# A change to a kernel

A Trainium2 kernel in raw Bass. Each change is traced through the code before it is run; then its result is given, and at the end why.

## The inputs

From the reference program:

~~~python
D_MODEL = 1024
BATCH = 1
SEQ = 512
DEPTH = 1
CHUNK = 64
GROUP_W = 512
N_GROUPS = 3
D_MIX = N_GROUPS * GROUP_W
H_A = 4
DH_A = GROUP_W // H_A
CONV_K = 4
POOL_WINDOWS = (2, 4, 8, 16)
N_POOL = len(POOL_WINDOWS)
DC_B = GROUP_W // N_POOL
H_C = 4
DH_C = GROUP_W // H_C
N_MEM = 256
EPS = 1e-6
_SIZES = (2 * GROUP_W, GROUP_W, GROUP_W, GROUP_W, 2 * H_A, GROUP_W, GROUP_W, GROUP_W, GROUP_W)
N_IN = sum(_SIZES)
_OFFS = tuple(int(v) for v in np.cumsum(_SIZES)[:-1])
SG_CHUNK = 128
SG_WIDTH = D_MODEL
SG_GROUPS = 8
SG_GROUP_DIM = SG_WIDTH // SG_GROUPS
GLA_HEADS = 4
GLA_KEY_DIM = D_MODEL // 2
GLA_VAL_DIM = D_MODEL
GLA_HEAD_K = GLA_KEY_DIM // GLA_HEADS
GLA_HEAD_V = GLA_VAL_DIM // GLA_HEADS
GLA_GATE_RANK = 16
GLA_GATE_TEMP = 16.0
GLA_CHUNK = 64
D_FF = 4 * D_MODEL
LN_EPS = 1e-5
DEEPNORM_ALPHA = (2.0 * DEPTH) ** 0.25
DEEPNORM_BETA = (8.0 * DEPTH) ** -0.25
D_IN = sum(SPLITS)
SPLIT_POINTS = [int(s) for s in np.cumsum(SPLITS)[:-1]]
def setup_inputs(seed=0):
    out = dict(first_inputs(seed))
    for name, value in second_inputs(seed + 1).items():
        if name != "x":
            out[name + "_2"] = value
    return out
def setup_inputs(seed=0):
    import zlib
    import numpy as np
    out = dict(_drawn_inputs(seed))
    spreads = {}
    factors = {'conv_b': 8.0,
     'mem_norm_g': 8.0,
     'b_in_2': 6.169,
     'sg_ln_g_2': 53.465,
     'sg_ln_b_2': 200.0,
     'sg_b_s_2': 6.223,
     'gla_w_gate2_2': 3.219,
     'gla_b_gate_2': 7.963,
     'gla_norm_g_2': 6.806,
     'ln1_b_2': 2.818,
     'ln2_b_2': 2.738,
     'pool_scale': 2.736,
     'mlstm_norm_g': 2.744}
    for name, (base, spread) in spreads.items():
        noise = np.random.default_rng([zlib.crc32(name.encode()), seed]).standard_normal(out[name].shape)
        drawn = base * np.exp(spread * noise) if base else spread * noise
        out[name] = __import__('jax').numpy.asarray(drawn.astype(out[name].dtype))
    for name, factor in factors.items():
        out[name] = (out[name] * factor).astype(out[name].dtype)
    return out
~~~

## The kernel

This version passes the check below. Parts that the changes do not touch are left out, as marked.

~~~python
import numpy as np
P = 128
S = 512
D = 1024
TT = S // P
KC = D // P
NMEM = 256
MT = NMEM // P
H = 4
GW = 512
RMS_EPS = 1e-6
LN_EPS = 1e-5
SCALE = float(P) ** -0.5
ALPHA = 2.0 ** 0.25
TEMP = 16
THIN = 16
STACK = 6 * THIN
# ... lines 18 to 20 left out
K1 = 1024
DV = 256
WARM_UP = 18
PAD = 8
# ... lines 25 to 27 left out
M1, M5, M6, M4, M3, M7, M2 = range(7)
# ... lines 29 to 36 left out
LN2_ORDER = (2, 3, 0, 1)
# ... lines 38 to 41 left out
def block_list(a):
# ... lines 43 to 67 left out
    low = 5 * D
    fm("q2", w_in2, 2 * D, D // 2)
    fm("k2", w_in2, 2 * D + D // 2, D // 2)
    tm("a_v", w_in2, D, D, (0, 1))
    fm("a_u", w_in2, 0, D)
    fm("g_a", w_in2, low + 16, D)
    fm("r", w_in2, 4 * D, D)
    fm("g_b", w_in2, low + 16 + D, D)
    fm("ff1", w_ff1, 0, 256)
    return blocks
def two_blocks(nc, a, out, x1_spill, m_spill, s_spill):
# ... lines 79 to 89 left out
    for n, (_, name, _) in enumerate(blocks):
# ... lines 91 to 96 left out
    def at(name, shape, offset, dt=f32):
        return nc.alloc_sbuf_tensor_at(name, shape, dt, offset=offset)
    def place(name, shape, dt=f32, size=4):
        n = int(np.prod(shape[1:])) * size
        t = at(name, shape, top[0], dt)
        top[0] += (n + 31) // 32 * 32
        return t
    RAW = [place(f"w_raw{i}", [P, 2048]) for i in range(2)]
    WH = [place(f"w_hi{i}", [P, 2048], f32r) for i in range(2)]
    WL = [place(f"w_lo{i}", [P, 2048], f32r) for i in range(2)]
    XS = top[0]
    top[0] += 32 * K1
    TURNED = top[0]
    TH = place("act_t_hi", [P, KC, S], f32r)
    TL = place("act_t_lo", [P, KC, S], f32r)
    A = top[0]
    top[0] += 88 * K1 + 64
    IDENT = place("ident", [P, P])
    TRIU = place("triu", [P, P])
    ONES = place("ones", [P, P])
    ROWS = place("reversed_rows", [P, 1], mybir.dt.uint32)
    VC = place("vector_columns_sb", [P, P + 2 + H + 2 * KC])
    THIN_RAW = place("thin_w_raw", [P, KC, THIN])
# ... lines 120 to 122 left out
    PINV = place("pool_edge", [P, 4, 16])
    NHALF = place("minus_half", [P, H])
    SSQ = place("mean_squares", [P, 16])
    RST = place("rstd", [P, 16])
    RTMP = place("rstd_tmp", [P, H])
    G8 = place("gates", [P, TT, 2 * H])
    LF = place("log_f", [P, TT, H])
    GT1 = place("gate_tmp", [P, TT, H])
    GG = place("i_minus_F", [P, TT, H])
    FS = place("F", [P, TT, H])
    FLOOR = place("den_floor", [P, TT, H])
    RDEN_PLACE = top[0]
    RDEN = place("den", [P, TT])
    NMR = at("minus_mean_times_rstd", [P, TT], RDEN_PLACE)
    SMX_PLACE = top[0]
    SMX = place("neg_max", [P, H])
    LNE = at("ln_epsilon", [P, 1], SMX_PLACE)
# ... lines 140 to 145 stand in the diff
    WL.append(at("w_lo2", [P, 2048], A + 48 * K1, f32r))
    WH.append(at("w_hi3_first", [P, 2048], TURNED, f32r))
    WL.append(at("w_lo3_first", [P, 2048], TURNED + 8 * K1, f32r))
# ... lines 149 to 153 left out
    MEM = at("mem", [P, MT, D], A + 32 * K1)
# ... lines 155 to 168 left out
    EE = at("decay", [P, H * S], XS)
# ... lines 170 to 172 left out
    QEC = at("q_decayed_right_halves", [P, H * S // 2], XS + 8 * K1)
    KE = at("k_decayed", [P, H * S], XS + 16 * K1)
    KEP = at("k_decayed_left_halves", [P, H * S // 2], XS + 16 * K1)
# ... lines 176 to 180 left out
    QKL = at("decayed_products", [P, H * S // 2], XS + 16 * K1)
# ... lines 182 to 184 left out
    SC = at("gla_scores", [P, H * TT, P], XS + 24 * K1)
    SCL = at("gla_scores_lo", [P, H, TT, P], XS + 24 * K1, f32r)
    RES = at("residual", [P, TT, D], A)
    XN = at("x_normed", [P, TT, D], A + 16 * K1)
    Y = at("y", [P, 12, S], A + 16 * K1)
# ... lines 190 to 200 left out
    XR = [[at(f"x_t_raw{u}{m}", [P, KC, 256], o + 8 * K1 * m) for m in range(2)] for u, o in enumerate((A + 16 * K1, A))]
    VOR = [at(f"w_vo_sums{i}", [P, 2048], o) for i, o in
           enumerate((A + 80 * K1 + 64, A + 32 * K1, A + 56 * K1, A + 64 * K1))]
    YOR = [at(f"w_out_sums{i}", [P, 2048], o) for i, o in enumerate((A + 56 * K1, A + 72 * K1))]
    VM_RAW = at("w_raw_vm0", [P, 2048], A + 64 * K1 + 64)
    VO0 = [at(f"w_vo_first_{s}", [P, 2048], XS + 8 * K1 * i, f32r) for i, s in enumerate(("hi", "lo"))]
    VOH, VOL = ([at(f"x_t_sum{i}_{s}", [P, 4, 256], o, f32r) for i, o in enumerate(places)]
                for s, places in (("hi", (XS, XS + 8 * K1, A + 76 * K1, A + 80 * K1)),
                                  ("lo", (XS + 4 * K1, XS + 12 * K1, XS + 12 * K1, A + 84 * K1))))
    FG = at("final_g_all", [P, D], A + 80 * K1 + 64)
    WG2 = at("w_gate2_repeated", [STACK, S], A + 84 * K1 + 64)
    PROB = [at(f"probs{i}", [P, H, NMEM], A + 56 * K1 + 4 * K1 * i) for i in range(2)]
    UP = at("u_padded", [P, 4, PAD + S], A + 40 * K1)
    PW = [at(f"pool_sum{i}", [P, PAD + S], A + 49 * K1 + 2560 * i) for i in range(2)]
    POOLW = at("pool_w_sb", [P, 4, P], A + 64 * K1)
    POOLWL = at("pool_w_lo", [P, 4, P], A + 64 * K1, f32r)
    POOLWH = at("pool_w_hi", [P, 4, P], A + 66 * K1, f32r)
# ... lines 218 to 223 stand in the diff
    K2 = at("k2", [P, H * S], A + 24 * K1)
    CUM = at("cum", [P, H * S], A + 32 * K1)
    V2 = at("v2", [P, TT, D], A + 40 * K1)
    V2H = at("v2_hi", [P, TT, D], A + 16 * K1, f32r)
    V2L = at("v2_lo", [P, TT, D], A + 40 * K1, f32r)
    SCH = at("gla_scores_hi", [P, H, TT, P], A + 32 * K1, f32r)
    VH = at("v_hat", [P, TT, D], A + 56 * K1)
    R = at("r_silu", [P, KC, S], A + 56 * K1)
    BV = at("b_v_all", [P, D], A + 72 * K1)
    WST = at("w_s_t", [P, 8, P], A + 72 * K1)
    BAV = at("b_av_all", [P, D], A + 76 * K1)
    BS = at("b_s_all", [P, 8, P], A + 76 * K1)
    ALT = at("a_low_t_hi_lo_hi", [STACK, S], A + 86 * K1 + 64, f32r)
    WG2S = at("w_gate2_hi_hi_lo", [STACK, S], A + 32 * K1, f32r)
    SGG = at("sg_g_all", [P, D], A + 80 * K1)
    SGB = at("sg_b_all", [P, D], A + 84 * K1)
    STATE = at("gla_state", [P, H, 256], A + 80 * K1)
    OJ = at("gla_o", [P, D], A + 84 * K1)
    L1G = at("ln1_g_all", [P, D], A + 72 * K1)
# ... lines 243 to 248 left out
    OLEFT = (XS, TURNED, TURNED + 8 * K1, TURNED + 16 * K1, XS + 24 * K1, A + 24 * K1)
    OLH, OLL = ([at(f"m_left{i}_{s}", [P, 4, 256], o + d, f32r) for i, o in enumerate(OLEFT)] for s, d in (("hi", 0), ("lo", 4 * K1)))
    OSUM = at("m_sum", [P, 4, 256], TURNED + 24 * K1)
# ... lines 252 to 257 left out
    UPH = [at(f"w_ff1_hi{i}", [P, 4, 256], o, f32r) for i, o in
           enumerate((base + 16 * K1, base + 20 * K1, base + 24 * K1, base + 28 * K1, A + 80 * K1))]
    UPL = [at(f"w_ff1_lo{i}", [P, 4, 256], o, f32r) for i, o in
           enumerate((base + 32 * K1, base + 36 * K1, base + 40 * K1, base + 44 * K1, A + 84 * K1))]
    S2 = at("hidden_sum_2", [P, QUADS, 4, 256], XS + 16 * K1)
    L2G = at("ln2_g_all", [P, D], XS + 16 * K1)
    L2B = at("ln2_b_all", [P, D], XS + 20 * K1)
    MH = [WH[0], at("w_hi3", [P, 2048], XS, f32r), WH[1]]
    ML_ = [WL[0], at("w_lo3", [P, 2048], XS + 8 * K1, f32r), WL[1]]
    MRAW = [at("w_raw2", [P, 2048], TURNED), RAW[0], RAW[1], at("w_raw3", [P, 2048], TURNED + 8 * K1)]
    MX = [TURNED + 16 * K1, A + 80 * K1, TURNED + 24 * K1, XS + 24 * K1]
    MXH = [at(f"hidden_hi{i}", [P, 4, 256], o, f32r)[:, :, :] for i, o in enumerate(MX)]
    MXL = [at(f"hidden_lo{i}", [P, 4, 256], o + 4 * K1, f32r)[:, :, :] for i, o in enumerate(MX)]
# ... lines 271 to 275 left out
    C_NORM, C_MEMN, C_CW, C_CB, C_MN, C_PS = 0, 8, 16, 48, 56, 60
# ... lines 277 to 281 left out
    with ctx:
        bank = [ctx.enter_context(nc.psum_tensor(f"bank{b}", [P, 512], f32)) for b in range(8)]
        def sem(name):
            return ctx.enter_context(nc.semaphore(name))
# ... lines 286 to 301 left out
        x_hi, x_lo = sem("x_hi_done"), sem("x_lo_done")
        bank_full = [sem(f"bank_full{b}") for b in range(8)]
        bank_free = [sem(f"bank_free{b}") for b in range(8)]
# ... lines 305 to 311 stand in the diff
                                                        ("poolw", "bv", "ws_and_bs", "sg", "w_vm0", "ln"))
        m_spilled, x1_spilled, x1_back, stored = (sem(s) for s in ("m_spilled", "x1_spilled", "x1_back", "stored"))
        ones_set, zeros_set, masks_set = (sem(s) for s in ("ones_set", "zeros_set", "masks_set"))
        squared, rstd_done = sem("squares_summed"), sem("rstd_done")
# ... lines 316 to 323 left out
        pooled, yb_done, x1_done = sem("pooled"), sem("yb_done"), sem("x1_done")
        lg_min, lg_softplus = sem("logit_min"), sem("logit_softplus")
# ... lines 326 to 333 stand in the diff
        vo_sum, vo_left_hi, vo_left_lo = (sem("x_t_sums" + s) for s in ("", "_hi", "_lo"))
# ... lines 335 to 340 stand in the diff
        turn, uses, block_done = {}, [0] * 8, {}
        def full(eng, key):
            b, u = turn[key]
            eng.wait_ge(bank_full[b], u + 1)
            return bank[b]
        def free(ins, key):
            ins.then_inc(bank_free[turn[key][0]], 1)
        def drained(eng, key):
            b, u = turn[key]
            eng.wait_ge(bank_free[b], u + 1)
# ... lines 351 to 366 left out
        WO_LEFT = (M1, M2, M5, "m0", "m1", M3, M6, M7, M4)
# ... lines 368 to 380 left out
        VO_AFTER = {GATES: (M1,), GATES + 1: (M2, M5), GATES + 2: (M3, M6), GATES + 3: (M7, M4),
# ... lines 382 to 393 left out
        def left_of(i, s):
            if i == M6:
                return S2[:, s, :, :]
            m, k = {M1: (0, 0), M5: (1, 0), M4: (1, 1), M3: (0, 0), M7: (1, 1), M2: (0, 1)}[i]
# ... lines 398 to 400 left out
        vo_w = [w.rearrange("(k c p) (n f) -> k n p c f", p=P, k=2, n=2)
                for w in (a["w_in"][0][:, 2 * GW:4 * GW], a["w_in_2"][0][:, 3 * D:4 * D])]
# ... lines 403 to 499 left out
        def _(pe):
# ... lines 501 to 533 left out
            def vo_product(i, between=None):
# ... lines 535 to 542 left out
                if m == M2: pe.wait_ge(vo_copied, 8 * u + 6)
# ... lines 544 to 707 left out
            def mlstm_sums(h):
                for b in (2, 3, 4):
                    drained(pe, ("ms", h, b))
                if h == 0:
                    for i in (M2, M7, M4):
# ... lines 713 to 761 left out
            def gate_logits():
                drained(pe, "thin_low")
                pe.wait_ge(gate2_lo, 1)
                for h in range(H):
                    dst = take(4 + h, ("lg", h))
                    give(pe.matmul(dst[:, :], WG2S[:, tile_of(h)], ALT[:, :], start=True, stop=True), ("lg", h))
# ... lines 768 to 772 left out
            def gla_pairs(level, half):
# ... lines 774 to 780 left out
                dst = take(6 + half, ("lv", level, half))
                for i in range(TT):
                    c = (half * TT + i) * P
# ... lines 784 to 790 stand in the diff
                if j == 0:
                    for h in range(H):
                        drained(pe, ("kdT", h))
                    pe.wait_ge(qcum_done, 1)
# ... lines 795 to 828 left out
            def turn_row(name, done, j):
                pe.wait_ge(done, j + 1)
                for i in range(2):
                    turn_four(lambda c: RES[:, j, tile_of(4 * i + c)], (2 if name == "x1T" else 6) + i, (name, j, i))
# ... lines 833 to 856 left out
            def w_out_products():
# ... lines 858 to 863 left out
                wo_done[M2] = wo_product(1, block_w[WO + 1], 2, onto=(vo_copied, 7))
# ... lines 865 to 1062 left out
        def _(act):
            links = [0]
            def link(ins):
                links[0] += 1
                ins.then_inc(act_chain, 1)
                act.wait_ge(act_chain, links[0])
# ... lines 1069 to 1107 left out
            def vo_first_copies():
                act.wait_ge(vo_first, 2)
                for t in range(2):
                    b = bank[VO_BANK[M1] + t]
                    act.activation(V[:, 2 + t, :, 0:P], quarters(b[:, :]), ACT.Copy).then_inc(vo_copied, 1)
                    act.activation(O[:, t, :], b[:, :], ACT.Copy, scale=-1.0).then_inc(vo_copied, 1)
                    act.activation(O[:, 2 + t, :], b[:, :], ACT.Copy, scale=-1.0).then_inc(vo_copied, 1)
# ... lines 1115 to 1140 left out
            def mean_squares(dst, src, c, before=0):
                if before:
                    act.wait_ge(squared, before)
                act.activation(dst, src, ACT.Square, scale=1 / 32, accum_out=SSQ[:, c:c + 1]).then_inc(squared, 1)
            def gates_softplus():
# ... lines 1146 to 1148 left out
                act.activation(GT1[:, :, :], GT1[:, :, :], ACT.Ln, bias=1.0).then_inc(softplus_done, 1)
            def mem_values_scaled():
                for j in range(MT):
                    drained(act, ("tm", first["vm"], j))
                    act.wait_ge(rstd_done, TT + j + 1)
                    act.activation(VM[:, j, :], VM[:, j, :], ACT.Copy, scale=RST[:, j:j + 1]).then_inc(vm_scaled, 1)
            def den_floor():
                drained(act, "m_columns")
                act.activation(FLOOR[:, :, :], FLOOR[:, :, :], ACT.Exp, scale=-1.0).then_inc(floor_done, 1)
# ... lines 1158 to 1162 left out
            def mlstm_exp(h):
                act.wait_ge(ml_arg, h + 1)
                act.activation(PP[h % 2][:, :], PP[h % 2][:, :], ACT.Exp, scale=-1.0).then_inc(ml_exp, 1)
            def softmax_exp(j):
                act.wait_ge(max_done, j + 1)
                for h in range(H):
                    b = full(act, ("cs", j, h // 2))
                    ins = act.activation(PROB[j % 2][:, h, :], b[:, (h % 2) * NMEM:(h % 2 + 1) * NMEM], ACT.Exp,
                                         bias=SMX[:, h:h + 1], scale=SCALE, accum_out=SSUM[:, h:h + 1])
# ... lines 1172 to 1180 left out
            def logits_softplus():
                for f, kw in ((ACT.Abs, None), (ACT.Exp, {"scale": -1.0}), (ACT.Ln, {"bias": 1.0})):
                    for h in range(H):
# ... lines 1184 to 1186 left out
                        ins = act.activation(b[:, :], b[:, :], f, **(kw or {"bias": col(C_GATE2 + h)}))
                        if f == ACT.Ln:
                            ins.then_inc(lg_softplus, 1)
                    if f != ACT.Ln:
                        link(ins)
# ... lines 1192 to 1198 left out
            def level_exp(l):
                act.wait_ge(lv_arg, 2 * (l + 1))
                act.activation(EE[:, :], EE[:, :], ACT.Exp, scale=1 / TEMP).then_inc(lv_exp, 1)
# ... lines 1202 to 1204 left out
            def squares_o(j):
                if j:
                    full(act, ("oT", j - 1, 1))
                for h in range(H):
                    b = full(act, ("o2", j, h // 2))
                    act.activation(OJ[:, h * DV:h * DV + DV], b[:, (h % 2) * DV:(h % 2 + 1) * DV], ACT.Square,
                                   scale=1 / 16, accum_out=SSQ[:, 10 + h:11 + h]).then_inc(squared, 1)
# ... lines 1212 to 1215 left out
            def x_chunks_hi(n):
                for c in TURN_X[n]:
                    b = full(act, ("xT", c))
                    act.activation(TH[:, c, :], b[:, :], ACT.Copy, scale=col(C_NORM + c)).then_inc(t_hi, 1)
            def side(n):
                if n in (1, 2):
                    for j in (2 * n - 2, 2 * n - 1):
                        act.wait_ge(x_in[j], 16)
                        mean_squares(XN[:, j, :], RES[:, j, :], MT + j)
                if n in (2, first["u"]):
                    i = 0 if n == 2 else 1
                    act.wait_ge(thin_in, 16 * (i + 1))
                    w = THIN_W[i][:, :, :, 0:THIN]
# ... lines 1229 to 1235 stand in the diff
                    link(act.activation(q, q, ACT.Copy, scale=SCALE))
                if n == GATES:
# ... lines 1238 to 1271 left out
                if n == LV + 2 * LEVELS - 5:
                    for half in range(2): last_level_hi(half)
# ... lines 1274 to 1286 stand in the diff
                    for h in range(H):
                        b = full(act, ("kdT", h))
                        act.activation(KDTH[:, h, :, :], quarters(b[:, :]), ACT.Copy).then_inc(split_hi, 1)
# ... lines 1290 to 1305 left out
            def drain(n):
# ... lines 1307 to 1316 left out
                if name in ("q", "k"):
                    c0 = 4 if name == "k" else 0
                    for key, c in fm:
                        b = full(act, key)
                        act.activation(QK[:, c0 + c, :], b[:, :], ACT.Identity, bias=col(C_CB + c0 + c),
                                       scale=col(C_CW + 24 + c0 + c)).then_inc(conv_first, 1)
# ... lines 1323 to 1326 left out
                to = {"u": lambda c: UP[:, c, PAD:PAD + S], "z_a": lambda c: Y[:, c, :],
                      "z_b": lambda c: Y[:, 4 + c, :], "z_c": lambda c: Y[:, 8 + c, :]}.get(name)
                if to:
                    if n == ML:
                        act.wait_ge(vo_left_lo, len(VO_LEFT))
                    for key, c in fm:
                        b = full(act, key)
                        free(act.activation(to(c), b[:, :], ACT.Silu if name[0] == "z" else ACT.Copy), key)
                        if name == "u" and c == 2: pooled_hi(1)
                        if name == "z_b" and c == 0: pooled_hi(3)
                if name in ("q2", "k2"):
                    for key, c in fm:
                        b = full(act, key)
                        if name == "q2":
                            ins = act.activation(Q2[:, c * S:c * S + S], b[:, :], ACT.Identity, bias=col(C_B2 + 16 + c), scale=SCALE)
                        else:
                            ins = act.activation(K2[:, c * S:c * S + S], b[:, :], ACT.Identity, bias=col(C_B2 + 20 + c))
# ... lines 1344 to 1349 left out
                if name in ("a_u", "g_a", "r", "g_b"):
                    for key, c in fm:
                        b = full(act, key)
                        if name == "a_u":
                            free(act.activation(U[:, c, :], b[:, :], ACT.Gelu_apprx_tanh, bias=col(C_B2 + c)), key)
                        if name == "g_a":
                            act.activation(b[:, :], b[:, :], ACT.Sigmoid, bias=col(C_B2G + c)).then_inc(ga_sig, 1)
# ... lines 1357 to 1360 left out
                        if name == "g_b":
                            act.activation(b[:, :], b[:, :], ACT.Sigmoid, bias=col(C_B2G + 8 + c)).then_inc(gb_sig, 1)
# ... lines 1363 to 1389 left out
            def w_out2_operands():
# ... lines 1391 to 1402 left out
                act.activation(WL[4][:, :], WH[4][:, :].bitcast(f32), ACT.Copy, scale=-1.0).then_inc(w2_hi, 1)
# ... lines 1404 to 1407 left out
                act.activation(W2L[:, :], W2H[:, :].bitcast(f32), ACT.Copy, scale=-1.0).then_inc(w2_hi, 1)
# ... lines 1409 to 1417 left out
            def h1_normed(j):
                act.wait_ge(centered, j + 1)
                act.activation(RES[:, j, :], RES[:, j, :], ACT.Identity, bias=NMR[:, j:j + 1],
                               scale=RST[:, j:j + 1]).then_inc(h1_done, 1)
# ... lines 1422 to 1485 left out
            def mem_chunks_hi(c0, c1, s):
                act.wait_ge(memt_in[s], 16)
                for c in range(c0, c1):
                    act.activation(MEMH[:, c, :], MEMT[:, c, :], ACT.Copy, scale=col(C_MEMN + c)).then_inc(t_hi, 1)
# ... lines 1490 to 1536 left out
            def right_hi(p):
                i, s = divmod(p, QUADS)
                if i in (M1, M3, M2):
                    act.wait_ge(quad_raw[s], 16 * (VO_LOADS[s] + 1 + (M1, M3, M2).index(i)))
# ... lines 1541 to 1570 left out
            def square_sum(q, r):
                act.wait_ge(ff1_relu, 3 * (q - 1) + r + 1)
                f = ff1_quadrant(q, *((0, 0), (1, 1), (0, 1))[r])
                act.activation(f, f, ACT.Square).then_inc(f1_done, 1)
            def square_last(q):
                act.wait_ge(last_relu, q)
                f = ff1_quadrant(q, 1, 0)
                act.activation(f, f, ACT.Square).then_inc(f1_done, 1)
# ... lines 1579 to 1614 left out
            square_sum(PAIRS - 1, 2)
            for p in range(2, PRODUCTS):
# ... lines 1617 to 1625 stand in the diff
            def link(ins):
                links[0] += 1
                ins.then_inc(dve_chain, 1)
                dve.wait_ge(dve_chain, links[0])
# ... lines 1630 to 1819 left out
            def mlstm_out(h):
# ... lines 1821 to 1842 left out
                dve.wait_ge(rstd_done, MT + TT + h + 1)
# ... lines 1844 to 1942 left out
            def products(h):
# ... lines 1944 to 1953 left out
                dve.tensor_tensor(QKP[:, :], Q2[:, c], K2[:, c], ALU.mult).then_inc(lv_qk, 1)
# ... lines 1955 to 1957 left out
            def last_level_products():
                half, left, right, view = level_views(LEVELS - 1)
                dve.wait_ge(lv_exp, LEVELS)
                to = [t[:, :].rearrange("p (b t) -> p b t", t=half) for t in (QEC, QKL)]
                dve.tensor_tensor(to[0], view(Q2)[:, :, right], view(EE)[:, :, right], ALU.mult).then_inc(lv_qk, 1)
                dve.tensor_tensor(to[1], view(K2)[:, :, left], view(EE)[:, :, left], ALU.mult).then_inc(lv_qk, 1)
# ... lines 1964 to 1971 left out
            def level_operands(l):
# ... lines 1973 to 1978 left out
                dve.tensor_tensor(QEC[:, :].rearrange("p (b t) -> p b t", t=half), view(Q2)[:, :, right], view(EE)[:, :, right],
                                  ALU.mult).then_inc(lv_qk, 1)
                keys, decays = (t[:, :].rearrange("p (c r b t) -> p r c b t", r=2, b=P // (2 * half), t=2 * half)[:, :, :, :, left]
                                for t in (K2, EE))
                to = KEP[:, :].rearrange("p (c b t) -> p c b t", b=P // (2 * half), t=2 * half)
                dve.tensor_tensor(to[:, :, :, left], keys[:, 0], decays[:, 0], ALU.mult).then_inc(lv_qk, 1)
                dve.tensor_tensor(to[:, :, ::-1, 2 * half - 1:half - 1:-1], keys[:, 1], decays[:, 1], ALU.mult).then_inc(lv_qk, 1)
            def diagonal_merge(h):
# ... lines 1987 to 1991 left out
                to = SC[:, h * TT:h * TT + TT, :].rearrange("p (c r) t -> p c (r t)", r=2)
                free(dve.copy_predicated(to, mask, b[:, :].rearrange("p (c t) -> p c t", c=TT // 2)), ("lv", -1, h))
            def level_merge(l, pair):
# ... lines 1995 to 2005 left out
                to = tiles.rearrange("p c t -> p (c t)").rearrange("p (c b t) -> p c b t", c=TT, t=2 * half)[:, :, :, right]
                mask = MASK[:, l, :].rearrange("p (b t) -> p b t", t=2 * half)[:, :, right]
# ... lines 2008 to 2014 stand in the diff
                cum = CUM[:, :].rearrange("p (c t) -> p c t", t=P)
# ... lines 2016 to 2023 stand in the diff
                dve.wait_ge(chunk_hi, 2 * j + 2)
                lower(SCL[:, :, j, :], scores_of(j), SCH[:, :, j, :]).then_inc(chunk_lo, 1)
# ... lines 2026 to 2031 left out
            def gla_norm(j):
                dve.wait_ge(rstd_done, MT + TT + H + TT + TT + j + 1)
                for i in range(2):
                    b = full(dve, ("o2", j, i))
                    free(dve.tensor_tensor(OJ[:, 512 * i:512 * i + 512].rearrange("p (a b) -> p a b", a=2),
                                           b[:, :].rearrange("p (a b) -> p a b", a=2),
# ... lines 2038 to 2044 stand in the diff
                        if j == 0:
                            ins = dve.tensor_copy(STATE[:, h, :], src)
                        else:
# ... lines 2048 to 2068 left out
            def half_stats(src, j, i):
                return dve.bn_stats(BN[:, j, i, :], src[:, j, 512 * i:512 * i + 512])
            def mean_var(j):
                return dve.bn_aggr(MV[:, j, :], BN[:, j, :, :].rearrange("p a b -> p (a b)"))
            def v_norm(j):
                dve.wait_ge(av_gelu, TT + j + 1)
                half_stats(VH, j, 0)
                link(half_stats(VH, j, 1))
                mean_var(j).then_inc(ln_var, 1)
                dve.wait_ge(sg_in, 32)
                dve.wait_ge(ln_var, j + 1)
                dve.scalar_tensor_tensor(VH[:, j, :], VH[:, j, :], MV[:, j, 0:1], SGG[:, :], ALU.subtract,
                                         ALU.mult).then_inc(v_centered, 1)
                dve.wait_ge(v_centered, j + 1)
                dve.wait_ge(rstd_done, MT + TT + H + TT + j + 1)
                dve.scalar_tensor_tensor(VH[:, j, :], VH[:, j, :], RST[:, j:j + 1], SGB[:, :], ALU.mult,
# ... lines 2085 to 2091 left out
            def sg_gate(i):
                if i == 0:
                    dve.wait_ge(ws_in, 32)
                for g in (2 * i, 2 * i + 1):
                    drained(dve, fm_key("a_u", g))
                    b = full(dve, ("sg", g))
                    link(dve.tensor_tensor(quarters(b[:, :]), quarters(b[:, :]),
# ... lines 2099 to 2105 left out
            def side(n):
                if n in (1, 2):
                    for j in (2 * n - 2, 2 * n - 1):
                        dve.wait_ge(rstd_done, j + 1)
                        dve.tensor_scalar(XN[:, j, :], RES[:, j, :], RST[:, MT + j:MT + j + 1], None, ALU.mult).then_inc(x_normed, 1)
# ... lines 2111 to 2115 left out
                if n == GATES:
                    x_t_raw(0, 1)
                    x_t_raw(0, 0)
                    b, r = full(dve, "thin_gates"), slice(0, 2 * THIN)
# ... lines 2120 to 2129 stand in the diff
                if n == GATES + 1:
                    dve.wait_ge(ident_in, 16)
                    for j in range(MT):
                        dve.wait_ge(rstd_done, TT + j + 1)
                        dve.tensor_scalar(MROWS[:, j, :], IDENT[:, :], RST[:, j:j + 1], None, ALU.mult).then_inc(mem_diagonals, 1)
# ... lines 2135 to 2219 left out
            def row_stats(j, half):
                if j >= 2 and half == 1: dve.wait_ge(vo_added, WO2_ADDS + WO2_PART[P7] + j - 1)
                ins = half_stats(RES, j, half)
                if half == (1 if j < 2 else 0):
                    link(ins)
                    mean_var(j).then_inc(ln_var, 1)
            def h1_times_g(j):
                if j == 0: dve.wait_ge(ln_in, 16)
                full(dve, ("h1T", j, 1))
                dve.tensor_tensor(RES[:, j, :], RES[:, j, :], L1G[:, :], ALU.mult).then_inc(h1_done, 1)
# ... lines 2230 to 2414 left out
            def x1_scale(j):
                dve.wait_ge(fg_wg2_in, 16 * (1 + STACK // THIN))
                dve.wait_ge(rstd_done, MT + TT + H + j + 1)
                r = RES[:, j, :]
                dve.scalar_tensor_tensor(r, r, RST[:, 6 + j:7 + j], FG[:, :], ALU.mult, ALU.mult).then_inc(x1_done, 1)
# ... lines 2420 to 2503 left out
            def squares(m):
# ... lines 2505 to 2548 left out
            def rows(m, n, t):
                return RES[:, 2 * m + t, 512 * n:512 * n + 512]
            def fold(i, t, *quadrants):
                key = ("ff2", i, t)
                b = full(dve, key)
                for m, n, op in quadrants:
                    ins = dve.tensor_tensor(rows(m, n, t), rows(m, n, t), b[:, :], op)
                free(ins, key)
                drained(dve, key)
            def fold_one(t):
                key = ("ff2", M1, t)
# ... lines 2560 to 2565 left out
            def last_stats(j, n):
                link(half_stats(RES, j, n))
                mean_var(j).then_inc(ln_var, 1)
            def last_norm(j, parts=1):
                r = LN2_ORDER.index(j)
                dve.wait_ge(ln_in, 16 * (3 + TT))
                dve.wait_ge(ln_var, 2 * TT + r + 1)
                dve.scalar_tensor_tensor(RES[:, j, :], RES[:, j, :], MV[:, j, 0:1], L2G[:, :], ALU.subtract,
                                         ALU.mult).then_inc(centered, 1)
                dve.wait_ge(centered, TT + r + 1)
                dve.wait_ge(rstd_done, MT + TT + H + 4 * TT + r + 1)
                link(dve.reciprocal(RST[:, j:j + 1], RST[:, j:j + 1]))
                for i in range(parts):
                    h = slice(i * D // parts, (i + 1) * D // parts)
                    dve.scalar_tensor_tensor(RES[:, j, h], RES[:, j, h], RST[:, j:j + 1], L2B[:, h], ALU.mult,
                                             ALU.add).then_inc(h2_done, 1)
            up_sums(1)
            left_sums()
            up_lo_of(1)
            left_sum_lo(SAL[2][:, :, :], turned(H1T, 1, 1), SAH[2][:, :, :], 1)
            up_sums(2)
# ... lines 2587 to 2594 left out
            for g in range(FF1_PRODUCTS):
# ... lines 2596 to 2604 left out
                if g == 6: squares(0)
                if g == 8: squares(1)
# ... lines 2607 to 2613 left out
            for p in range(2, PRODUCTS):
# ... lines 2615 to 2623 left out
                if i == M6 and s >= 2:
                    sum_four(s)
                    fold(M5, s - 2, (1, 1, ALU.add))
                if i == M4 and s >= 2: fold(M6, s - 2, (0, 1, ALU.add))
                if i == M4 and s >= 2: sum_three(s - 2)
                if i == M3 and s < 2: sum_three(s + 2)
                if i == M3 and s >= 2: fold(M4, s - 2, (1, 0, ALU.add))
                if i == M7 and s >= 2:
                    fold(M3, s - 2, (0, 1, ALU.add))
                    half_stats(RES, s - 2, 1)
            for t in range(2):
                fold(M7, t, (1, 0, ALU.subtract), (1, 1, ALU.add))
                half_stats(RES, 2 + t, 0)
# ... lines 2637 to 2646 stand in the diff
            def link(ins):
                links[0] += 1
                ins.then_inc(pool_chain, 1)
                pool.wait_ge(pool_chain, links[0])
            def rstd(dst, src, w, mean, eps):
                if roots[0]:
                    pool.wait_ge(rstd_done, roots[0])
                roots[0] += 1
                link(pool.tensor_scalar(RTMP[:, 0:w], src, mean, eps, ALU.mult, ALU.add))
                pool.tensor_tensor(dst, RTMP[:, 0:w], NHALF[:, 0:w], ALU.pow).then_inc(rstd_done, 1)
# ... lines 2657 to 2660 left out
            link(pool.memset(NHALF[:, :], -0.5))
            for i, c in enumerate((2, 3, 4, 5, 0, 1)):
                pool.wait_ge(squared, i + 1)
                rstd(RST[:, c:c + 1], SSQ[:, c:c + 1], 1, 1.0, RMS_EPS)
# ... lines 2665 to 2677 left out
            for h in range(H):
                pool.wait_ge(ml_ss, h + 1)
                rstd(RST[:, 10:14], SSQ[:, 10:14], 4, 1 / P, RMS_EPS)
# ... lines 2681 to 2693 left out
            load_all(BV[:, :], a["b_in_2"][0, 3 * D:4 * D], bv_in)
            for j in range(TT):
                pool.wait_ge(squared, MT + TT + j + 1)
                rstd(RST[:, 6 + j:7 + j], SSQ[:, 6 + j:7 + j], 1, 1.0, RMS_EPS)
            pool.wait_ge(x1_done, TT)
            pool.dma_start(x1_spill.rearrange("(j p) n -> p j n", p=P), RES[:, :, :]).then_inc(x1_spilled, 16)
            pool.memset(LNE[:, :], LN_EPS).then_inc(ones_set, 1)
# ... lines 2701 to 2707 left out
            load_all(BAV[:, :], a["b_in_2"][0, D:2 * D], bv_in)
# ... lines 2709 to 2716 left out
            for j in range(TT):
                pool.wait_ge(ln_var, j + 1)
                rstd(RST[:, j:j + 1], MV[:, j, 1:2], 1, 1.0, LN_EPS)
# ... lines 2720 to 2737 left out
            pool.dma_start(RES[:, :, :], x1_spill.rearrange("(j p) n -> p j n", p=P)).then_inc(x1_back, 16)
# ... lines 2739 to 2743 left out
            for j in range(TT):
# ... lines 2745 to 2747 left out
                pool.wait_ge(ln_var, TT + j + 1)
                rstd(RST[:, j:j + 1], MV[:, j, 1:2], 1, 1.0, LN_EPS)
                pool.wait_ge(rstd_done, roots[0])
                pool.tensor_scalar(NMR[:, j:j + 1], MV[:, j, 0:1], RST[:, j:j + 1], -1.0, ALU.mult, ALU.mult).then_inc(centered, 1)
            for j in range(TT):
                pool.wait_ge(h1_done, TT + j + 1)
                pool.dma_start(RES[:, j, :], a["ln1_b_2"][0].partition_broadcast(P), accum_op=ALU.add).then_inc(ln_in, 16)
# ... lines 2755 to 2768 left out
        def _(sp):
# ... lines 2770 to 2780 left out
            def load_x(j):
                sp.dma_start(RES[:, j, :], a["x"][0, j * P:j * P + P, :]).then_inc(x_in[j], 16)
# ... lines 2783 to 2811 left out
            sp.wait_ge(vo_lo, vo_count(M2))
            sp.dma_start(four_chunks(VOR[1]), vo_w[0][1, 1]).then_inc(quad_raw[1], 16)
            for n in range(GATES + 3, ff1_0):
                if n == WO + 2:
# ... lines 2816 to 2819 left out
                    for i in range(STACK // THIN):
                        sp.dma_start(WG2[THIN * i:THIN * (i + 1), :], a["gla_w_gate2_2"][0]).then_inc(fg_wg2_in, 16)
# ... lines 2822 to 2876 left out
            for i, j in enumerate(LN2_ORDER[:-1]):
                sp.wait_ge(h2_done, i + 1)
                sp.dma_start(out[0, j * P:j * P + P, :], RES[:, j, :]).then_inc(stored, 16)
            j = LN2_ORDER[-1]
            for i in range(2):
                sp.wait_ge(h2_done, TT + i)
                h = slice(i * D // 2, (i + 1) * D // 2)
                sp.dma_start(out[0, j * P:j * P + P, h], RES[:, j, h]).then_inc(stored, 16)
# ... lines 2885 to 2923 left out
~~~

## The check

Each version is built for the chip and then run in the instruction-level simulator with its race detector on. The run must end, and the outputs must be finite and agree with the reference within bounds. A version can fail by a data race, a semaphore race, a deadlock, NaN or inf, wrong values, a read of memory that it has not written, or a refusal by the build. The simulator fills memory that was never written with NaN and refuses most reads of bytes that still belong to an earlier tile.

## Change 1, to the kernel above

~~~diff
--- before.py
+++ after.py
@@ -140,6 +140,7 @@
     SSUM = place("row_sum", [P, H])
     BN = place("bn", [P, TT, 2, 6])
     MV = place("mean_var", [P, TT, 2])
+    LH = place("last_half_moments", [P, 8])
     ETOT = place("exp_total", [P, H * TT])
     assert top[0] <= 229344, top[0]
     WH.append(at("w_hi2", [P, 2048], A + 40 * K1, f32r))
@@ -218,6 +219,7 @@
     UPD = at("pooled_hi", [P, 4, S], XS + 24 * K1, f32r)
     UPDL = at("pooled_lo", [P, 4, PAD + S], A + 40 * K1, f32r)
     SINK = at("squares_sink", [P, D], A + 68 * K1)
+    SINK_LAST = at("last_squares_sink", [P, 512], TURNED)
     U = at("u_gelu", [P, KC, S], A)
     WSR = at("w_s_by_source", [P, 8, P], A)
     Q2 = at("q2", [P, H * S], A + 16 * K1)
@@ -305,7 +307,7 @@
         ident_in, columns_in, tables_in, thin_in, fg_wg2_in = (
             sem(s + "_in") for s in ("ident", "columns", "tables_and_masks", "thin", "fg_and_wg2"))
         thin_hi, thin_lo = sem("thin_hi"), sem("thin_lo")
-        gate2_hi, gate2_lo, low_hi = sem("w_gate2_hi"), sem("w_gate2_lo"), sem("a_low_hi")
+        low_hi, gate2_lo = sem("w_gate2_then_a_low_hi"), sem("w_gate2_lo")
         mem_in, mb_in = [sem(f"mem_in{j}") for j in range(MT)], sem("m_all_in")
         x_in = [sem(f"x_in{j}") for j in range(TT)]
         poolw_in, bv_in, ws_in, sg_in, vm0_loaded, ln_in = (sem(s + "_in") for s in
@@ -326,8 +328,7 @@
         lv_arg, lv_exp, lv_qk = sem("level_arg"), sem("level_exp"), sem("level_operands")
         av_gelu, v_centered, vhat_done, ga_sig, gb_sig = (sem(s) for s in
                                                           ("av_gelu", "v_centered", "vhat_done", "ga_sigmoid", "gb_sigmoid"))
-        qc_exp, qcum_done, kd_arg, kd_exp, kd_done, etot_done = (sem("gla_" + s) for s in
-                                                                ("qcum_exp", "qcum", "kdec_arg", "kdec_exp", "kdec", "exp_total"))
+        gla_exps, qcum_done, kd_arg = (sem("gla_" + s) for s in ("total_queries_keys_exp", "qcum", "kd_arg_then_done"))
         split_hi, chunk_hi, chunk_lo = sem("q_c_probs_t_pooled_and_kdec_t_hi"), sem("gla_chunk_hi"), sem("gla_chunk_lo")
         m_ready = sem("m_ready")
         vo_hi, vo_lo = (sem("w_vo_" + s) for s in ("hi", "lo"))
@@ -335,6 +336,7 @@
         xr_done = sem("x_t_raw_done")
         vo_first, vo_copied, vo_added, o_done = (sem("vo_" + s) for s in ("first_product", "first_copied", "part_added", "o_sigmoid"))
         centered = sem("ln_centered")
+        last_moments, last_shift, last_squares = (sem("last_tile_" + s) for s in ("half_moments", "shift", "squares"))
         ln_var, h1_done, h2_done, f1_done = sem("ln_var"), sem("h1_done"), sem("h2_done"), sem("f1_done")
         pool_chain, dve_chain, act_chain = sem("pool_chain"), sem("dve_chain"), sem("act_chain")
         block = ctx.enter_context(nc.Block())
@@ -784,7 +786,7 @@
                     last = pe.matmul(dst[:, tile_of(i)], KEP[:, c:c + P], QEC[:, c:c + P], start=True, stop=True)
                 give(last, ("lv", level, half))
             def kdec_turn():
-                pe.wait_ge(kd_done, 1)
+                pe.wait_ge(kd_arg, 2)
                 for h in range(H):
                     turn_four(lambda j: KE[:, h * S + j * P:h * S + j * P + P], 2 + h, ("kdT", h))
             def gla_out(j):
@@ -1229,7 +1231,7 @@
                     act.activation(w, THIN_RAW[:, :, :].unsqueeze(2).to_broadcast(w.shape), ACT.Copy).then_inc(thin_hi, 1)
                 if n == LOW:
                     act.wait_ge(fg_wg2_in, 16 * (1 + STACK // THIN))
-                    act.activation(WG2S[:, :], WG2[:, :], ACT.Copy).then_inc(gate2_hi, 1)
+                    act.activation(WG2S[:, :], WG2[:, :], ACT.Copy).then_inc(low_hi, 1)
                     b = full(act, "thin_low")
                     act.activation(ALT[:, :], b[0:STACK, :], ACT.Identity, bias=VC[0:STACK, C_LOW:C_LOW + 1]).then_inc(low_hi, 1)
                     q = VC[:, C_B2 + 16:C_B2 + 20]
@@ -1274,13 +1276,13 @@
                 if n == GO - 3:
                     act.wait_ge(lv_qk, LAST_LEVEL + 6)
                     act.activation(ETOT[:, :], CUM[:, :].rearrange("p (c t) -> p c t", t=P)[:, :, P - 1], ACT.Exp,
-                                   scale=1 / TEMP).then_inc(etot_done, 1)
-                    act.activation(EE[:, :], CUM[:, :], ACT.Exp, scale=1 / TEMP).then_inc(qc_exp, 1)
+                                   scale=1 / TEMP).then_inc(gla_exps, 1)
+                    act.activation(EE[:, :], CUM[:, :], ACT.Exp, scale=1 / TEMP).then_inc(gla_exps, 1)
                 if n == GO - 2:
                     act.wait_ge(kd_arg, 1)
-                    act.activation(EE[:, :], EE[:, :], ACT.Exp, scale=1 / TEMP).then_inc(kd_exp, 1)
+                    act.activation(EE[:, :], EE[:, :], ACT.Exp, scale=1 / TEMP).then_inc(gla_exps, 1)
                 if n == GO - 1:
-                    act.wait_ge(kd_done, 1)
+                    act.wait_ge(kd_arg, 2)
                     chunk_split(0)
                     act.wait_ge(x1_spilled, 16 * 3)
                     chunk_split(1)
@@ -1617,9 +1619,19 @@
                 left_hi(p)
                 right_hi(p)
             act.wait_ge(ones_set, 3)
-            for i, j in enumerate(LN2_ORDER):
+            def last_root(j):
+                act.wait_ge(last_moments, 1)
+                drained(act, ("ff2", M2, 1))
+                act.activation(SINK_LAST[:, :], RES[:, j, 0:512], ACT.Square, bias=LH[:, 2:3], accum_out=LH[:, 6:7]).then_inc(last_squares, 1)
+                link(act.activation(LH[:, 4:5], LH[:, 5:6], ACT.Square, scale=1 / D, bias=LH[:, 3:4]))
+                act.activation(LH[:, 4:5], LH[:, 4:5], ACT.Identity, scale=-1.0, bias=LH[:, 1:2]).then_inc(last_shift, 1)
+                act.wait_ge(last_shift, 1)
+                act.wait_ge(last_squares, 1)
+                act.activation(RST[:, j:j + 1], LH[:, 6:7], ACT.Sqrt, scale=1 / D, bias=LH[:, 4:5]).then_inc(rstd_done, 1)
+            for i, j in enumerate(LN2_ORDER[:-1]):
                 act.wait_ge(ln_var, 2 * TT + i + 1)
                 act.activation(RST[:, j:j + 1], MV[:, j, 1:2], ACT.Sqrt, bias=LNE[:, :]).then_inc(rstd_done, 1)
+            last_root(LN2_ORDER[-1])
         @block.vector
         def _(dve):
             links = [0]
@@ -2008,7 +2020,7 @@
                 free(dve.copy_predicated(to, mask.unsqueeze(1).to_broadcast([P, TT, 2 * nb, half]),
                                          b[:, :].rearrange("p (c b t) -> p c b t", c=TT, t=half)), ("lv", l, pair))
             def q_cum():
-                dve.wait_ge(qc_exp, 1)
+                dve.wait_ge(gla_exps, 2)
                 dve.tensor_tensor(QE[:, :], Q2[:, :], EE[:, :], ALU.mult).then_inc(qcum_done, 1)
             def k_dec_arg():
                 dve.wait_ge(qcum_done, 1)
@@ -2016,8 +2028,8 @@
                 dve.tensor_tensor(EE[:, :].rearrange("p (c t) -> p c t", t=P), cum[:, :, P - 1:P].to_broadcast([P, H * TT, P]),
                                   cum, ALU.subtract).then_inc(kd_arg, 1)
             def k_dec():
-                dve.wait_ge(kd_exp, 1)
-                dve.tensor_tensor(KE[:, :], K2[:, :], EE[:, :], ALU.mult).then_inc(kd_done, 1)
+                dve.wait_ge(gla_exps, 3)
+                dve.tensor_tensor(KE[:, :], K2[:, :], EE[:, :], ALU.mult).then_inc(kd_arg, 1)
             def chunk_split(j):
                 dve.wait_ge(chunk_hi, 2 * j + 1)
                 lower(V2L[:, j, :], V2[:, j, :], V2H[:, j, :]).then_inc(chunk_lo, 1)
@@ -2038,7 +2050,7 @@
                                            RST[:, 10 + 2 * i:12 + 2 * i].unsqueeze(2).to_broadcast([P, 2, DV]),
                                            ALU.mult), ("o2", j, i))
                 if j < TT - 1:
-                    dve.wait_ge(etot_done, 1)
+                    dve.wait_ge(gla_exps, 1)
                     for h in range(H):
                         b = full(dve, ("kv", j, h // 2))
                         src = b[:, (h % 2) * DV:(h % 2 + 1) * DV]
@@ -2120,10 +2132,10 @@
                     free(dve.tensor_scalar(GATES_T[:, :], b[r, :], VC[r, C_BG:C_BG + 1], None, ALU.add), "thin_gates")
                 if n == LOW:
                     r = slice(4 * THIN, 6 * THIN)
-                    dve.wait_ge(gate2_hi, 1)
+                    dve.wait_ge(low_hi, 1)
                     lower(WG2S[r, :], WG2[r, :], WG2S[r, :]).then_inc(gate2_lo, 1)
                     b, r = full(dve, "thin_low"), slice(2 * THIN, 4 * THIN)
-                    dve.wait_ge(low_hi, 1)
+                    dve.wait_ge(low_hi, 2)
                     free(dve.scalar_tensor_tensor(ALT[r, :], b[r, :], VC[r, C_LOW:C_LOW + 1], ALT[r, :].bitcast(f32),
                                                   ALU.add, ALU.subtract), "thin_low")
                     x_t_raw(1, 1)
@@ -2637,10 +2649,26 @@
                 last_stats(2 + t, 1)
             last_norm(2)
             last_norm(3)
-            for t in range(2):
-                fold(M2, t, (0, 0, ALU.add))
-                last_stats(t, 0)
-                last_norm(t, t + 1)
+            def last_half_moments(j):
+                link(dve.bn_aggr(LH[:, 0:2], BN[:, j, 1, :]))
+                dve.tensor_scalar(LH[:, 1:2], LH[:, 1:2], 0.5, LN_EPS, ALU.mult, ALU.add)
+                dve.tensor_scalar(LH[:, 3:4], LH[:, 0:1], -0.5, None, ALU.mult)
+                dve.tensor_scalar(LH[:, 7:8], LH[:, 0:1], 0.5, None, ALU.mult)
+                dve.tensor_scalar(LH[:, 2:3], LH[:, 0:1], -1.0, None, ALU.mult).then_inc(last_moments, 1)
+                dve.wait_ge(last_moments, 1)
+            def last_fold(j):
+                key = ("ff2", M2, 1)
+                b = full(dve, key)
+                r = RES[:, j, 0:512]
+                free(dve.scalar_tensor_tensor(r, r, 1.0, b[:, :], ALU.mult, ALU.add, accum_out=LH[:, 5:6]), key)
+                drained(dve, key)
+                dve.tensor_scalar(MV[:, j, 0:1], LH[:, 5:6], 1 / D, LH[:, 7:8], ALU.mult, ALU.add).then_inc(ln_var, 1)
+            fold(M2, 0, (0, 0, ALU.add))
+            last_stats(0, 0)
+            last_norm(0)
+            last_half_moments(1)
+            last_fold(1)
+            last_norm(1, 2)
         @block.gpsimd
         def _(pool):
             links, roots = [0], [0]
~~~

### Trace

1. The hunks, in order.
- `LH` [P, 8] fp32 is placed, 32 bytes per partition, moving `ETOT` up by 32.
- `SINK_LAST` [P, 512] fp32 aliases `TURNED` to `TURNED` + 2 KiB.
- `gate2_hi` is folded into `low_hi`.
- `qc_exp`, `kd_exp` and `etot_done` become `gla_exps`. `kd_done` folds into `kd_arg`.
- `last_moments`, `last_shift` and `last_squares` are new.
- PE `kdec_turn` waits `kd_arg` 2.
- ACT: increments and waits are renamed at LOW, GO-3, GO-2 and GO-1.
- ACT tail: three roots stay in the loop; `last_root` handles tile 1.
- DVE: waits are renamed in `q_cum`, `k_dec`, `gla_norm` and LOW.
- DVE tail: tile 0 is folded as before. Tile 1 uses `last_half_moments(1)`, `last_fold(1)` and `last_norm(1, 2)`.

2. Space and semaphore number. `LH` needs 32 bytes under `assert top[0] <= 229344`. Lines that set and move `top[0]` are left out, so the total cannot be formed, and the growth is one 32-byte unit. Semaphores: 3 + 6 become 2 + 3, and three are added, one fewer in all.

3. Can the merged `low_hi` be met by the wrong increment? ACT issues the `WG2S` copy (value 1), then the `ALT` activation (value 2). The Trainium skill's PSUM page calls ScalarE's queue strict FIFO, and both increments hang on engine instructions. DVE's `low_hi` 1 therefore means the copy, and `dve.wait_ge(low_hi, 2)` means `ALT`. PE's `gate_logits` waits for `gate2_lo` 1 and for `thin_low` to be drained, both behind these DVE waits. This closes.

4. `gla_exps`: the `ETOT` exp gives 1, the `EE` exp gives 2, and the GO-2 exp gives 3.
- `gla_norm(0)` waits 1, which is `ETOT`.
- `q_cum` waits 2. Value 3 cannot arrive early, since that exp waits `kd_arg` 1, which follows `qcum_done` 1, which follows `q_cum`.
- `k_dec` waits 3, the exp of the keys.

The increments all come from one engine, in the order that the waits expect.

5. `kd_arg`: `k_dec_arg` gives 1. `k_dec` gives 2, only after `gla_exps` 3, which itself follows ACT's `kd_arg` 1. ACT at GO-1 and PE's `kdec_turn` wait 2. There is no cycle and no ambiguous value. Whether a left-out line still uses an old name cannot be seen.

6. Tail counts. `LN2_ORDER` = (2, 3, 0, 1), TT = 4. `ln_var` reaches 9, 10 and 11 through `last_stats` of tiles 2, 3 and 0. `last_fold(1)` makes it 12. `last_norm(1, 2)` has r = 3 and waits 2·4+3+1 = 12, so the count is right. `rstd_done` gets three increments from the loop and one from `last_root`, matching its r + 1 term. ACT's last root needs `last_moments` 1 and the bank free of `("ff2", M2, 1)`. Both come from DVE before any DVE wait for that root, so no deadlock appears.

7. Are the moments right? `BN[:, 1, 1, :]` was filled by `half_stats(RES, s - 2, 1)` at M7 with s = 3, and later links on DVE cover it. With mB and vB the mean and variance of columns 512 to 1023:
- LH1 = vB/2 + eps, LH2 = -mB, LH3 = -mB/2, LH7 = mB/2.
- LH5 is the sum of columns 0 to 511 after the fold, so `MV` = LH5/1024 + mB/2, the full mean.
- LH6 = Σ(x - mB)² over the first half.
- LH4 = (LH5/1024 - mB/2)², which is (mean - mB)², then becomes vB/2 + eps - (mean - mB)².
- The root is sqrt(LH6/1024 + LH4), which equals sqrt(variance + eps).

The algebra holds. The DVE accumulator is taken as a sum.

8. Ordering inside `LH`. `bn_aggr` is linked before LH0 and LH1 are read. Four scalar ops write different columns, and the last carries `last_moments`, waited for by DVE and ACT. LH5 is read by DVE after `drained(dve, key)` and by ACT after `drained(act, ("ff2", M2, 1))`. On ACT, LH4's first write is linked, its second is waited for through `last_shift`, and LH6 through `last_squares`. No column is crossed.

9. `SINK_LAST` over `TURNED`: who may still read there? `w_raw2`, `m_left1` and the first-stage weights share it. ACT writes after bank free of the M2, t = 1 product. M2 is index 6, the last product, and DVE freed it after `full`. Matmuls complete in program order, so PE reads are finished, and DVE's earlier reads precede its own fold. No printed line touches those bytes afterwards. This closes on the printed code.

10. Operands. The fold has one PSUM input and an SBUF output, `LH` scalars are [P, 1] fp32, and the ACT biases are pointers. Nothing illegal is visible.

11. New read of `RES`: does anything keep DVE off it? ACT runs `act.activation(SINK_LAST[:, :], RES[:, j, 0:512], ACT.Square, ...)` with j = 1 once the bank is free. DVE has only `drained(dve, key)`, a small `tensor_scalar` into `MV` with `ln_var` becoming 12, and then `last_norm(1, 2)`. That waits `ln_in`, already loaded by earlier calls, and `ln_var` 12, its own increment. It then issues `dve.scalar_tensor_tensor(RES[:, j, :], RES[:, j, :], MV[:, j, 0:1], L2G[:, :], ALU.subtract, ALU.mult)`, overwriting columns 0 to 1023 of tile 1.

12. Is there a hidden order? The wait on `rstd_done`, which would imply ACT finished, stands after this write and after `centered`. `last_squares` is waited for only by ACT. `last_moments` is DVE's own increment. The unchanged `last_norm` was safe when ACT read only `MV`; now ACT also reads `RES`. ACT's 512-column read and DVE's write both start from the same bank release, with no edge between them. If DVE overtakes, LH6 would sum centred and scaled values, so the numbers could go wrong too.

13. Weighing. The merged semaphores, counts, algebra and sink close. The unordered pair on `RES[:, 1, 0:512]`, ACT reading and DVE writing, exists on every schedule, and the race detector should report it before outputs are compared. The forecast is a data race in the tail.

Verdict before the run: it fails with a data race (chance of passing: 4 in 100).

### Result

The version failed with a data race.

~~~text
RaceCondition: Single-core race (core 0)
WRITE(residual_136) without proper synchronization with prior op READ(residual_136) which is Activation instruction #577, but this WRITE is only synchronized with Activation instructions through #576.
Prior Instruction I-7884 : ACT Activation wait:S[bank_free3]>=35 out=[dt.float32@last_squares_sink_185_set:[[512, 128], [1, 512]], dt.float32@last_half_moments_83_set+6:[[8, 128], [1, 1]]] in=[dt.float32@residual_136_set+1024:[[4096, 128], [1, 512]], dt.float32@last_half_moments_83_set+2:[[8, 128], [1, 1]], 1, 0] func=ActivationFunctionType.Square  update:S[last_tile_squares]++1
Current Instruction I-9947 : DVE TensorScalarPtr wait:S[ln_var]>=12 out=[dt.float32@residual_136_set+1024:[[4096, 128], [1, 1024]]] in=[dt.float32@residual_136_set+1024:[[4096, 128], [1, 1024]], dt.float32@mean_var_82_set+2:[[8, 128], [1, 1]], dt.float32@ln2_g_all_251_set:[[1024, 128], [1, 1024]]] op0=AluOpType.subtract reverse0=False op1=AluOpType.mult reverse1=False apply_transpose=False is_tensor_scalar_addr=False is_scalar_tensor_tensor=True is_tensor_tensor_scan=False negate_second_output=False  update:S[ln_centered]++1
~~~

## Trying a fix

Steps 11 and 12 found this: Activation #577, the Square into `SINK_LAST`, reads tile 1 of `residual_136`, while the DVE write waits only for `ln_var` 12. The write needs `last_squares` 1; a wait before `last_norm(1, 2)` supplies it and spares the other tiles.

~~~diff
--- before.py
+++ after.py
@@ -2669,4 +2669,5 @@
             last_half_moments(1)
             last_fold(1)
+            dve.wait_ge(last_squares, 1)
             last_norm(1, 2)
         @block.gpsimd
~~~

`last_squares` rises once, on completion of the ACT Square, so DVE overwrites `RES[:, 1, :]` only after that read. ACT needs `last_moments` 1 and the freed bank first, and DVE supplies both before the new wait, so no cycle forms. No space or count changes. The remaining risk is a second fault hidden by the first, such as the accumulator's meaning in `last_fold` or an unseen user of `TURNED`; the algebra and printed lines make that unlikely. Chance of passing: 88 in 100.

The patched version passed the check.

The pass confirms that ordering the DVE write after ACT's Square clears the race in the simulator; the patched version was not run on a chip. The patch cures the fault and gives up only the overlap of that read with the centring write. The same wait could end `last_fold`. "waits only for `ln_var` 12" is inexact: `last_norm` also has `dve.wait_ge(ln_in, 16 * (3 + TT))`, which does not order ACT's read.

## Why change 1 failed

The rule is that a write has to be ordered after every other engine's read of the old bytes. The Trainium skill's overview page supplies it: engines run in parallel, and unsynchronised access to the same memory is a real hazard. Before the change, ACT's last root read `MV` and `LNE` but not `RES`, so `last_norm` needed no such wait. On a chip, DVE overtaking ACT would spoil the sum of squares. ACT may usually stay ahead, but nothing guarantees it (not run).

The trace in hindsight. The forecast was right, and steps 11 and 12 decided it. Step 12's "ACT read only `MV`" leaves out the bias `LNE`, which does not change the finding. Recounted, `ln_var` goes 8, then 9, 10, 11 and 12, the semaphores fall from 9 to 8, and the moment algebra holds. Step 9 on earlier users of `TURNED` and step 2 on space rested partly on left-out lines. The build reached simulation, which settles the space doubt. The patched version passed with the merged semaphores, moments and sink unchanged, which settles those doubts for the simulator only.

To carry over. When a change makes a second engine read a buffer that an existing helper rewrites in place, check that the helper's first write to those bytes is ordered after that read, by a wait in the helper, before the call, or through a chain of other waits. A wait that stands only before the reader's result is used can come too late.
